# A change to a kernel

A Trainium2 kernel in raw Bass. Each change is traced through the code before it is run; then its result is given, and at the end why.

## The inputs

From the reference program:

~~~python
D_MODEL = 1024
BATCH = 1
SEQ = 512
DEPTH = 2
PLE_DIM = 256
N_EVEN = (DEPTH + 1) // 2
N_ODD = DEPTH // 2
RG_WIDTH = 512
RG_BLOCKS = 8
RG_BLOCK = RG_WIDTH // RG_BLOCKS
RG_CONV = 4
RG_C = 8.0
ML_HEADS = 4
ML_HEAD_DIM = 128
ML_WIDTH = ML_HEADS * ML_HEAD_DIM
ML_CONV = 4
ML_CHUNK = 64
HY_IN = 2 * RG_WIDTH + 4 * ML_WIDTH + 2 * ML_HEADS
HY_MIX = RG_WIDTH + ML_WIDTH
AT_HEADS = 16
AT_KV_HEADS = 4
AT_HEAD_DIM = 64
WINDOW = 128
ROPE_THETA = 10000.0
AT_QKV = (AT_HEADS + 2 * AT_KV_HEADS) * AT_HEAD_DIM
FF_DIM = 3 * D_MODEL
FF_CONV = 3
EPS = 1e-6
N_MIXERS = 4
MACARON_W = 0.5
D_FF = 2816
ROPE_BASE = 10000.0
REL_BUCKETS = 32
REL_MAX_DIST = 128
MLA_HEADS = 16
MLA_Q_RANK = 384
MLA_KV_RANK = 256
MLA_NOPE = 64
MLA_ROPE = 32
MLA_V = 64
MLA_Q_BLOCK = 128
RWKV_HEAD = 64
RWKV_HEADS = D_MODEL // RWKV_HEAD
RWKV_DECAY_LORA = 64
RWKV_A_LORA = 64
RWKV_GATE_LORA = 160
RWKV_GN_EPS = 64e-5
MOBA_HEADS = 16
MOBA_HEAD_DIM = D_MODEL // MOBA_HEADS
MOBA_BLOCK = 256
def setup_inputs(seed=0):
    out = dict(first_inputs(seed))
    for name, value in second_inputs(seed + 1).items():
        if name != "x":
            out[name + "_2"] = value
    return out
def setup_inputs(seed=0):
    import zlib
    import numpy as np
    out = dict(_drawn_inputs(seed))
    spreads = {}
    factors = {'norm_ple': 4.528,
     'rg_b_a': 8.0,
     'rg_b_x': 8.0,
     'ml_conv_b': 6.232,
     'at_q_norm': 8.0,
     'at_k_norm': 8.0,
     'at_sinks': 4.555,
     'ff_conv_b': 3.777,
     'mla_q_norm_2': 8.0,
     'mla_kv_norm_2': 4.984,
     'rwkv_wd1_2': 5.166,
     'rwkv_wd2_2': 4.75,
     'rwkv_a0_2': 4.839,
     'rwkv_gn_w_2': 12.382,
     'rwkv_gn_b_2': 29.003,
     'rwkv_k_k_2': 2.773,
     'rwkv_r_k_2': 3.326}
    for name, (base, spread) in spreads.items():
        noise = np.random.default_rng([zlib.crc32(name.encode()), seed]).standard_normal(out[name].shape)
        drawn = base * np.exp(spread * noise) if base else spread * noise
        out[name] = jnp.asarray(drawn.astype(out[name].dtype))
    for name, factor in factors.items():
        out[name] = (out[name] * factor).astype(out[name].dtype)
    return out
~~~

## The kernel

This version passes the check below. Parts that the changes do not touch are left out, as marked.

~~~python
from contextlib import ExitStack
import numpy as np
import concourse.bass as bass
from concourse import mybir
F32 = mybir.dt.float32
I32 = mybir.dt.int32
ALU = mybir.AluOpType
ACT = mybir.ActivationFunctionType
AX = mybir.AxisListType.X
P = 128
T = 512
NB = T // P
DB = 1024 // P
RING = 3
TILE = 16
# ... lines 16 to 20 left out
LORA_G = 160
DECAY = float(np.exp(-0.5))
STAGES = []
def stage(name, products, smalls, blocks):
    STAGES.append((name, products, smalls, blocks))
# ... lines 26 to 53 left out
stage("mla", 0, 0, 0)
stage("mla_out", DB, 0, DB * DB)
second_ffn(8)
# ... lines 57 to 64 stand in the diff
def starts():
    at, m, s, w = {}, 0, 0, 0
    for name, products, smalls, blocks in STAGES:
        at[name] = (m, s, w)
# ... lines 69 to 71 left out
AT = starts()
# ... lines 73 to 78 left out
PARTS_TAKEN = ("P6", "P7", "P5", "P4", "P3")
HY_PARTS = {"conv": (0, 96), "gates": (160, 8), "v": (168, 32), "o": (128, 32), "g": (96, 32)}
HY_PRODUCTS = {"conv": 0, "gates": 12, "v": 14, "o": 18, "g": 22}
# ... lines 82 to 87 stand in the diff
def stream():
    tiles, place, skipped, plain = [], {}, 0, None
    for name, _, _, blocks in STAGES:
        w, n = AT[name][2], int("".join(c for c in name if c.isdigit()) or -1)
        if name == f"up{n}" and n in QUARTERED:
            for p in range(QUARTERED[n]):
                of = []
# ... lines 95 to 101 left out
            plain = None
        elif name == f"down{n}" and n in DOWNS:
# ... lines 104 to 108 left out
            plain = None
        else:
            order = range(blocks)
            if name == "hy_in":
# ... lines 113 to 119 stand in the diff
                place[w + b] = (len(tiles) - 1, plain)
                at, of = w + b + skipped, tiles[-1][1]
# ... lines 122 to 131 stand in the diff
    return tiles, place
STREAM, PLACE = stream()
TILE_OF = {what: n for n, (what, _) in enumerate(STREAM) if what}
QUARTER_TILES = {what: g for g, what in enumerate(TILE_OF)}
# ... lines 136 to 145 stand in the diff
    return sum(len(pieces(t)) for t in range(n % RING, n + 1, RING))
def plain_tiles(n):
    return sum(what is None for what, _ in STREAM[:n + 1])
def part_order():
    part, taken, copied = {}, {}, {}
    for n, ff in QUARTERED.items():
        up, down, tiles = f"up{n}", f"down{n}", len(chunks(ff))
# ... lines 153 to 195 left out
VAT, NV = {}, 0
for _name, _n in VECTORS.items():
# ... lines 198 to 205 stand in the diff
    NC += _n
def constants():
# ... lines 208 to 216 left out
    turn = np.zeros((P, P))
    for j in range(64, 96):
        turn[j + 16 if j < 80 else j - 16, j] = -1.0 if j < 80 else 1.0
# ... lines 220 to 229 stand in the diff
    c["sel"] = sel.reshape(P, 512)
    k = np.arange(2 * P)
# ... lines 232 to 240 stand in the diff
        def sb(name, *shape):
            return ctx.enter_context(nc.sbuf_tensor(name, [P, *shape], F32))
        names = {}
        def S(name):
            if name not in names:
                names[name] = ctx.enter_context(nc.semaphore(name))
            return names[name]
        X = sb("residual", DB, T)
        H = sb("normed", DB, T)
        A = sb("area_a", 24, T)
        B = sb("area_b", 24, T)
        ring = sb("weight_ring", RING, TILE * P)
        TM = sb("temporary", 4, T)
        SQ = sb("squares", 2, T)
        RB = sb("rstd", T)
        PT = sb("per_layer_input", 2, T)
        D = sb("area_d", 10, T)
# ... lines 258 to 263 stand in the diff
        SC = D[:, 5:8, :].rearrange("p a t -> p (a t)")
        SA = D[:, 8:10, :]
        bank = [ctx.enter_context(nc.psum_tensor(f"bank{b}", [P, T], F32)) for b in range(8)]
        def vec(name, j):
            return V[:, VAT[name] + j, :]
        def const(name, j=0, n=P):
            return C[:, CAT[name] + j * n:CAT[name] + (j + 1) * n]
        product_full, small_full = S("product_full"), S("small_full")
        product_done = [S(f"product_done{b}") for b in range(4)]
        small_done = [S(f"small_done{b}") for b in range(4)]
        def pbank(m):
            return bank[m % 4]
        def sbank(s):
            return bank[4 + s % 4]
        def full(eng, m):
            eng.wait_ge(product_full, m + 1)
        def done(eng, m):
            eng.wait_ge(product_done[m % 4], m // 4 + 1)
        def sfull(eng, s):
            eng.wait_ge(small_full, s + 1)
        def sdone(eng, s):
            eng.wait_ge(small_done[s % 4], s // 4 + 1)
# ... lines 286 to 358 left out
        def hy_in(what, j=0):
            return AT["hy_in"][0] + HY_PRODUCTS[what] + j
        HY_SMALL = {}
        for what, heads in (("rg", range(8)), ("columns", (0,)), ("rows", range(8)), ("scores", (0, 1)), ("sums", (0,)),
                            ("scores", (2,)), ("sums", (1,)), ("square", (0,)), ("scores", (3,)), ("sums", (2,)),
                            ("square", (1,)), ("sums", (3,)), ("square", (2, 3))):
# ... lines 365 to 367 left out
        def hy_small(what, hd=0, part=0):
# ... lines 369 to 378 left out
        def at_columns(what, w):
            o = 16 * ("max", "sum", "sink", "one").index(what) + 4 * (w % 4)
            return SM[:, o:o + 4]
        def at_scores(v):
            return AT["at"][0] + v
# ... lines 384 to 393 stand in the diff
        MLAG = 3
        def mla_scores(u):
# ... lines 396 to 405 left out
        STEPS = [(c, g) for c in range(NB) for g in range(4)]
        HEAD = 64
        low_scratch = nc.dram_tensor("low_scratch", (P, 64 * P), F32).ap()
        inverse_scratch = nc.dram_tensor("inverse_scratch", (2, 2, P, 1024), F32).ap()
        def rw_in(what, j=0):
            return AT["rw_in"][0] + RW_PRODUCTS[what] + (2 * j if what in ("w2", "a2") else j)
        def rw_in_small(what, j):
            return AT["rw_in"][1] + {"spread": 0, "low": 8, "bonus": 40}[what] + j
        def mixed_with(what, k):
            place = ("k", "w1", "a1", "g", "v", "r").index(what)
            return 2 * DB + 2 * k + place - 1 if what in ("a1", "g") else DB * place + k + 1
        KEY_SUMS, KEY_NORM = bank[4][:, 0:64], D[:, 9, 416:480]
        def chunk(c):
            return slice(c * P, (c + 1) * P)
        def by_head(x):
            return x.rearrange("p (e t) -> p e t", t=P)
# ... lines 422 to 433 left out
        LOW32 = D[:, 2, :]
# ... lines 435 to 440 left out
        TOK = [flat[:, 768 * q:768 * q + 768].rearrange("p (b t) -> p b t", t=P) for q in range(2)]
        Z = D[:, 5, 256:512].rearrange("p (z v) -> p z v", v=HEAD)
        U = D[:, 9, 256:512].rearrange("p (e v) -> p e v", v=HEAD)
        START = [D[:, 0, 256 * q:256 * q + 256].rearrange("p (b t) -> p b t", t=P) for q in range(2)]
        STATE = RB[:, :].rearrange("p (j v) -> p j v", v=HEAD)
# ... lines 446 to 458 stand in the diff
            for k in range(DB):
                sp.dma_start(X[:, k, :], X_T[k * P:(k + 1) * P, :]).then_inc(S(f"x_landed{k}"), 16)
            sp.dma_start(C[:, :], io["constants"]).then_inc(S("constants_landed"), 16)
            tiles = io["weights"]
            rw_tile = PLACE[AT["rw_in"][2] + RW_PARTS["k"][0]][0]
            def store_low(g):
                for c in range(NB):
# ... lines 466 to 468 left out
                    sp.dma_start(low_scratch[:, n * T:(n + 1) * T], staging(n)).then_inc(S(f"low_stored{n % 2}"), 16)
# ... lines 470 to 484 left out
            def load_step(i):
# ... lines 486 to 493 left out
                for n, into in ((0, D32), (1, D32T)):
                    for b in range(4):
# ... lines 496 to 498 left out
                        sp.dma_start(by_head(into[i % 2])[rows, :, rows], source).then_inc(S(f"step_landed{i % 2}"), 16)
                n = NB * g + c
                sp.dma_start(LOW_T[i % 2], low_scratch[:, n * T:(n + 1) * T]).then_inc(S(f"step_landed{i % 2}"), 16)
            for n, (_, _) in enumerate(STREAM):
# ... lines 503 to 516 left out
                if n >= RING:
                    before = STREAM[n - RING][0]
                    if before is None:
# ... lines 520 to 528 stand in the diff
                sp.wait_ge(S("result_ready"), k + 1)
                sp.dma_start(io["out"][k * P:(k + 1) * P, :], H[:, k, :]).then_inc(S("result_stored"), 16)
            sp.wait_ge(S("result_stored"), 16 * DB)
        @block.gpsimd
        def _(po):
# ... lines 534 to 539 left out
            po.dma_start(PT[:, :, :], io["p"][0]).then_inc(S("p0_landed"), 16)
            for h in range(4):
                for j in range(NB):
                    po.wait_ge(S("ml_exp"), 4 * h + j + 1)
                    w = B[:, 12 + 4 * (h % 2) + j, j * P:(j + 1) * P]
                    po.tensor_tensor(w, w, const("upto"), ALU.mult).then_inc(S("ml_masked"), 1)
# ... lines 546 to 570 left out
            po.dma_start(PT[:, :, :], io["p"][1]).then_inc(S("p1_landed"), 16)
# ... lines 572 to 595 left out
            def invert(h, steps):
# ... lines 597 to 606 left out
                for j in range(31):
                    below, upto = 31 - j, j + 1
                    part = rank_one[:, 0:below * upto].rearrange("p (t s) -> p t s", s=upto)
# ... lines 610 to 612 left out
                    po.tensor_tensor(part, column, row, ALU.mult).then_inc(S("inverse_step"), 1)
# ... lines 614 to 620 left out
            by_token = KEY_NORM.rearrange("p (t h) -> p t h", h=16)
            po.wait_ge(S("key_rstd"), 1)
            for j in range(DB):
                if j >= 2:
                    sfull(po, rw_in_small("spread", j - 2))
# ... lines 626 to 639 stand in the diff
        def _(pe):
            at = {"m": 0, "s": 0, "w": 0, "free_inc": 0, "open": 0}
            def mm(out, lhsT, rhs, start, stop, inc=None):
                i = pe.matmul(out, lhsT, rhs, start=start, stop=stop)
                if inc is not None:
                    i.then_inc(inc, 1)
                elif at["free_inc"]:
                    i.then_inc(tile_used, at["free_inc"])
                    at["free_inc"] = 0
            def weight(n=1):
                w = at["w"]
                tile, b = PLACE[w]
                assert PLACE[w + n - 1] == (tile, b + n - 1)
                if b == 0:
                    at["free_inc"], at["open"] = at["free_inc"] + at["open"], 1
                    tile_landed(pe, tile)
                at["w"] = w + n
                return ring[:, tile % RING, b * P:(b + n) * P]
            def product():
                m = at["m"]
                at["m"] += 1
                if m >= 4:
                    pe.wait_ge(product_done[m % 4], m // 4)
                return m
            def small():
                s = at["s"]
                at["s"] += 1
                if s >= 4:
                    pe.wait_ge(small_done[s % 4], s // 4)
                return s
            def begin(name):
# ... lines 671 to 677 stand in the diff
                    pe.wait_ge(small_done[3], at["s"] // 4)
                if n in (3, 6):
                    fill(norm_bank, T, T)
# ... lines 681 to 709 left out
            def token_major(rhs_of, kb, cols, ready):
                ms = []
# ... lines 712 to 742 left out
            def part(out, left, right, ni, begins, ends, ready=None):
# ... lines 744 to 747 left out
            def quarter(what, name, p, ni, i0, source, sums, begins, ends, ready=None):
# ... lines 749 to 860 left out
            def square_sum(hd):
                s = small()
                pe.wait_ge(S("ml_square"), hd + 1)
                mm(sbank(s)[:, :], const("ones"), SQ[:, hd % 2, :], True, True, small_full)
# ... lines 865 to 909 left out
            def square_sum(j):
                s = small()
                pe.wait_ge(S("at_square"), j + 1)
                mm(sbank(s)[:, :], const("halves"), SQ[:, j % 2, :], True, True, small_full)
# ... lines 914 to 1082 left out
            def spread(j):
                s = small()
                pe.wait_ge(S("key_widened"), j + 1)
                for t in range(NB):
                    mm(sbank(s)[:, t * P:(t + 1) * P], SQ[:, j % 2, t * P:(t + 1) * P],
                       const("ident"), True, True, small_full if t == NB - 1 else None)
# ... lines 1089 to 1130 left out
            for j in range(8):
                ms = [product(), product()]
# ... lines 1133 to 1167 left out
            def low64(i):
# ... lines 1169 to 1180 left out
            def to_z(i):
                c, g = STEPS[i]
                ms = [product(), product()]
# ... lines 1184 to 1188 left out
            def to_y(i):
                c, g = STEPS[i]
                ms = [product(), product()]
# ... lines 1192 to 1194 left out
                for n, left in enumerate((B, A)):
                    for b in range(2):
                        for half in range(2):
                            rows, j, o = slice(64 * half, 64 * half + 64), 2 * g + b, (2 * n + b) * P
                            mm(pbank(ms[half])[:, o:o + P], left[rows, 8 + j, chunk(c)], A[rows, j, chunk(c)], True, True,
                               product_full if n and b else None)
            def token_values(i):
# ... lines 1202 to 1209 stand in the diff
                for n, x in enumerate((B, A)):
                    for b in range(2):
                        q = 2 * n + b
                        t = pe.transpose(pbank(m)[:, q * P:(q + 1) * P], x[:, 8 + 2 * g + b, chunk(c)], const("ident"))
                t.then_inc(product_full, 1)
# ... lines 1215 to 1256 left out
            def state(i):
                tok = TOK[i % 2]
                s = small()
                done(pe, RW_PRODUCT["keys", i])
                halves = slice(0, 64), slice(64, P)
                for b in range(2):
                    for half, rows in enumerate(halves):
                        mm(sbank(s)[rows, 64 * b:64 * b + 64], tok[:, b, rows], U[:, 2 * half + b, :], True, False)
# ... lines 1265 to 1270 stand in the diff
            to_y(0)
            low64(0)
# ... lines 1273 to 1275 left out
            for i in range(16):
# ... lines 1277 to 1283 left out
                u(i)
                if more:
# ... lines 1286 to 1335 stand in the diff
                        (lambda k: done(pe, gn_gate(k))) if j == 0 else settled)
            norm_sum(11)
# ... lines 1338 to 1342 left out
        def _(act):
            count = {"n": 0}
            def a(out, in_, func, **kw):
                return act.activation(out, in_, func, **kw)
            def own(i):
                count["n"] += 1
                i.then_inc(S("scalar_step"), 1)
                act.wait_ge(S("scalar_step"), count["n"])
            def took(i, m):
                i.then_inc(product_done[m % 4], 1)
            def stook(i, s):
                i.then_inc(small_done[s % 4], 1)
            def square(n, i):
# ... lines 1356 to 1364 left out
                a(SQ[:, i % 2, :], X[:, k, :], ACT.Square).then_inc(S("square_ready"), 1)
            def norm(n, first=0):
# ... lines 1367 to 1373 left out
                a(ROOT, norm_bank[:, 0:NB], ACT.Sqrt, scale=1 / 1024, bias=vec("eps", 0)).then_inc(S("norm_root"), 1)
                for k in range(1, DB if 6 <= n < 12 else 0):
                    act.wait_ge(S("normed_scaled"), (DB - 1) * (n - 6) + k)
                    a(H[:, k, :], H[:, k, :], ACT.Identity, bias=MODS[:, 24 * (n - 6) + k, :]).then_inc(S("normed_ready"), 1)
            def ada_load(g):
# ... lines 1379 to 1382 left out
                act.dma_start(w[:, 0:k * P], io["weights"][b // TILE][:, b % TILE * P:]).then_inc(ada_landed[g % 2], 16)
                act.dma_start(w[:, k * P:24 * P], io["weights"][b // TILE + 1][:, 0:(24 - k) * P])\
                    .then_inc(ada_landed[g % 2], 16)
            def up_gelu(n, layer):
# ... lines 1387 to 1392 left out
                for p in range(FF1):
# ... lines 1394 to 1396 left out
                    a(copy_of("p1", p), part_bank("P1"), ACT.Identity).then_inc(part_copied, 1)
# ... lines 1398 to 1563 left out
            def up_silu(n):
# ... lines 1565 to 1574 left out
                tiles = len(chunks(ff))
                for q in range(DB // 2):
# ... lines 1577 to 1579 left out
                    a(copy_of("p1", q), part_bank("P1"), ACT.Identity).then_inc(part_copied, 1)
# ... lines 1581 to 1590 left out
            for j in range(5):
# ... lines 1592 to 1596 left out
                a(SQ[:, j % 2, :], B[:, 16 + j, :], ACT.Square).then_inc(S("mla_square"), 1)
# ... lines 1598 to 1608 left out
            scale = float(96 ** -0.5)
            for w in range(8 * NB + MLAG - 1):
                for half in range(2):
                    if w < 8 * NB:
# ... lines 1613 to 1616 left out
                        a(mla_probs(u), mla_scores(u)[:, 0:(n + 1) * P], ACT.Exp, scale=scale,
                          bias=mla_columns("max", w)[:, half:half + 1],
                          accum_out=mla_columns("sum", w)[:, half:half + 1]).then_inc(S("mla_exp"), 1)
# ... lines 1620 to 1632 left out
            for j in range(DB + 1):
# ... lines 1634 to 1637 left out
                if j >= 1:
# ... lines 1639 to 1641 left out
                    a(SQ[:, (j - 1) % 2, :], B[:, j - 1, :], ACT.Square).then_inc(S("kk_square"), 1)
# ... lines 1643 to 1647 left out
            a(KEY_NORM, KEY_NORM, ACT.Sqrt).then_inc(S("key_root"), 1)
            for j, (out, rows) in enumerate(((PT[:, 0, :], P), (PT[0:32, 1, :], 32))):
# ... lines 1650 to 1655 stand in the diff
                    full(act, m)
                    took(a(B[:, first + j, :], pbank(m)[:, :], ACT.Sigmoid, bias=vec(name, j)), m)
# ... lines 1658 to 1689 left out
            def start(i):
                act.wait_ge(S("rw_carried"), i - 3)
# ... lines 1692 to 1695 left out
                        .then_inc(S("rw_start"), 1)
            def token_major_copies(i):
# ... lines 1698 to 1712 stand in the diff
            for i, (c, g) in enumerate(STEPS):
                s = RW_SMALL["z", i]
                sfull(act, s)
                stook(a(Z, sbank(s)[:, 0:256].rearrange("p (z v) -> p z v", v=HEAD), ACT.Identity), s)
                if i + 1 < 16:
# ... lines 1718 to 1737 stand in the diff
        @block.vector
        def _(dve):
# ... lines 1740 to 1742 left out
            ts, tt, stt = dve.tensor_scalar, dve.tensor_tensor, dve.scalar_tensor_tensor
            def own(i):
                count["n"] += 1
                i.then_inc(S("vector_step"), 1)
                dve.wait_ge(S("vector_step"), count["n"])
            def took(i, m):
                i.then_inc(product_done[m % 4], 1)
            def stook(i, s):
                i.then_inc(small_done[s % 4], 1)
            def norm(n, gain, shift=None, out=None, between=None):
                dve.wait_ge(S("norm_root"), n + 1)
                dve.reciprocal(RSTD, ROOT).then_inc(S("rstd_ready"), 1)
# ... lines 1755 to 1766 left out
            def add_square(n, i):
                if 1 <= i < 6:
# ... lines 1769 to 1771 left out
                    tt(RB[:, :], SQ[:, 0, :] if i == 1 else RB[:, :], SQ[:, i % 2, :], ALU.add).then_inc(S("squares_added"), 1)
# ... lines 1773 to 1792 left out
            def ada_half(layer, h):
# ... lines 1794 to 1799 left out
                for k in range(4 * (h % 2), 4 * (h % 2) + 4):
                    part, c = w[:, k:24:DB, :], SM[:, 80 + k:81 + k]
# ... lines 1802 to 1813 left out
                def gated(p):
                    dve.wait_ge(S("gelu_ready"), done_taps + p + 1)
                    tt(A[:, p, :], GATE, upper_of(p), ALU.mult).then_inc(part_taken, 1)
# ... lines 1817 to 1970 left out
            def gated(hd):
                sdone(dve, hy_small("sums", hd, 0))
                sdone(dve, hy_small("square", hd))
                own(dve.reciprocal(TM[:, 1, :], TM[:, 1, :]))
                own(stt(TM[:, 2, :], A[:, hd, :], vec("ml_norm", hd), TM[:, 1, :], ALU.mult, ALU.mult))
                done(dve, hy_in("o", hd))
                tt(B[:, hd, :], TM[:, 2, :], A[:, 8 + hd, :], ALU.mult).then_inc(S("y_ml"), 1)
# ... lines 1978 to 2104 left out
                def gated(p):
                    part_is_copied(dve, name, p, "act")
                    part_is_taken(dve, name, p, "P3")
                    tt(A[:, p, :], GATE, UPPER, ALU.mult).then_inc(part_taken, 1)
                    if p % 2:
                        part_is_taken(dve, name, p, "MUL")
                        hidden_sum(ff, p // 2)
# ... lines 2112 to 2182 left out
            for j0, n, name in ((0, 3, "mla_q_norm"), (3, 2, "mla_kv_norm")):
# ... lines 2184 to 2186 left out
                for j in range(n):
                    b = B[:, 16 + j0 + j, :]
                    stt(b, b, vec(name, j), t, ALU.mult, ALU.mult).then_inc(S("mla_normed"), 1)
# ... lines 2190 to 2196 left out
            tt(kr, kr, TM[64:96, 2, :], ALU.add).then_inc(S("mla_key"), 1)
# ... lines 2198 to 2213 left out
            scale = float(96 ** -0.5)
            for w in range(8 * NB + MLAG + 1):
                if w < 8 * NB:
                    n, most = w % NB, mla_columns("max", w)
                    for half in range(2):
                        u = 2 * w + half
# ... lines 2220 to 2226 stand in the diff
                if 1 <= w <= 8 * NB:
                    dve.wait_ge(S("mla_exp"), 2 * w)
                    dve.reciprocal(mla_columns("one", w - 1), mla_columns("sum", w - 1)).then_inc(S("mla_one_over"), 1)
# ... lines 2230 to 2253 left out
            for j in range(DB):
                done(dve, rw_in("k", j))
                ts(B[:, j, :], A[:, 8 + j, :], vec("rwkv_k_k", j), None, ALU.mult).then_inc(S("kk_raw"), 1)
# ... lines 2257 to 2265 left out
            dve.reciprocal(KEY_NORM, KEY_NORM).then_inc(S("key_rstd"), 1)
# ... lines 2267 to 2285 left out
            def scaled(j):
# ... lines 2287 to 2292 left out
                tt(B[:, 8 + j, :], B[:, 8 + j, :], TM[:, j % 2, :], ALU.mult).then_inc(S("rw_scaled"), 1)
# ... lines 2294 to 2302 left out
            dve.memset(TM[:, :, :], 0.0).then_inc(S("blocks_cleared"), 1)
# ... lines 2304 to 2308 left out
            def bonus(j):
# ... lines 2310 to 2324 left out
            def each(m):
                return m.unsqueeze(1).to_broadcast([P, 4, P])
# ... lines 2327 to 2333 stand in the diff
                stook(tt(D64, by_head(D32[i % 2])[0:64, :, 0:64], sbank(s)[0:64, 0:256].rearrange("p (e t) -> p e t", t=64),
                         ALU.add), s)
# ... lines 2336 to 2354 left out
            def carry(i):
                c, g = STEPS[i]
                sdone(dve, RW_SMALL["state", i - 4])
# ... lines 2358 to 2363 stand in the diff
            to_y(0)
            inverse64(0)
            for i, (c, g) in enumerate(STEPS):
# ... lines 2367 to 2377 left out
                s = RW_SMALL["u", i]
                sfull(dve, s)
# ... lines 2380 to 2413 stand in the diff
            add_quartered("down11", 5)
            norm(12, lambda k: vec("final_g", k), out=S("result_ready"))
# ... lines 2416 to 2423 left out
def _gate_up(w, half):
    order = np.arange(2 * half).reshape(2, half // P, P).transpose(1, 0, 2).reshape(-1)
    return _blocks(w[:, order])
def _weights(i):
    hy, at = i["hy_w_in"][0], i["at_w_qkv"][0]
# ... lines 2429 to 2432 left out
        own = np.concatenate([_gate_up(i["ff_w_up"][l], 3072), _blocks(i["ff_w_down"][l])]).reshape(24, 24, P, P)
# ... lines 2434 to 2466 left out
def _vectors(i):
    def cols(a):
        return np.asarray(a, np.float32).reshape(-1, P).T
    b = i["hy_b_in"][0]
    gates = np.zeros((P, 2), np.float32)
# ... lines 2472 to 2486 left out
    half = np.float32(10000.0) ** (-np.arange(32, dtype=np.float32) * np.float32(2.0 / 64))
# ... lines 2488 to 2492 left out
    return np.concatenate([v[n] for n in VECTORS], axis=1)[:, :, None].astype(np.float32, copy=False)
# ... lines 2494 to 2501 left out
def kernel(**inputs):
# ... lines 2503 to 2523 left out
    for name, a in arrays.items():
        dt = I32 if name == "positions" else F32
        io[name] = nc.dram_tensor(f"in_{name}_dram", a.shape, dt, kind="ExternalInput").ap()
    io["out"] = nc.dram_tensor("out_dram", (1024, T), F32, kind="ExternalOutput").ap()
# ... lines 2528 to 2530 left out
~~~

## The check

Each version is built for the chip and then run in the instruction-level simulator with its race detector on. The run must end, and the outputs must be finite and agree with the reference within bounds. A version can fail by a data race, a semaphore race, a deadlock, NaN or inf, wrong values, a read of memory that it has not written, or a refusal by the build. The simulator fills memory that was never written with NaN and refuses most reads of bytes that still belong to an earlier tile.

## Change 1, to the kernel above

~~~diff
--- before.py
+++ after.py
@@ -57,8 +57,8 @@
 second_ffn(9)
 stage("norm10", 0, 0, 0)
 stage("rw_in", 24 + 2 + 16 + 2, 8 + 32 + 8, 24 * DB + 2 * DB + 16 + 2 * DB)
-stage("rw", 7 * 16, 8 * 16, 0)
-stage("rw_g", 8 + 1, 16, 16)
+stage("rw", 7 * 16 - 4, 8 * 16 - 4 + 15, 0)
+stage("rw_g", 8, 1 + 8, 16)
 stage("rw_out", DB, 0, DB * DB)
 second_ffn(11)
 stage("norm12", 0, 0, 0)
@@ -82,6 +82,7 @@
 RW_PARTS = {"k": (64, 64), "w1": (192, 8), "a1": (200, 8), "g": (208, 16), "w2": (224, 8), "a2": (232, 8),
             "v": (128, 64), "r": (0, 64)}
 RW_PRODUCTS = {"k": 0, "w1": 8, "a1": 9, "g": 10, "w2": 12, "a2": 13, "v": 28, "r": 36}
+GATE_BLOCKS = [8 * h + b for h in range(2) for b in (0, 2, 4, 6, 1, 3, 5, 7)]
 LOW_BESIDE = {2: 0, 3: 1, 4: 2, 5: 3}
 def chunks(ff):
     return [(k, min(8, ff - k)) for k in range(0, ff, 8)]
@@ -113,7 +114,14 @@
                 order = [b for first, n_blocks in HY_PARTS.values() for b in range(first, first + n_blocks)]
             if name == "rw_in":
                 order = [b for first, n_blocks in RW_PARTS.values() for b in range(first, first + n_blocks)]
+            if name == "rw_g":
+                order = GATE_BLOCKS
             for b in order:
+                quarter = b % 8 // 2 if name == "rw_g" and b % 2 else None
+                if quarter:
+                    place[w + b] = (len(tiles) - 1, plain - 1)
+                    tiles[-1][1].append((plain - 1, 1, w + b + skipped, quarter))
+                    continue
                 if plain is None or plain == TILE:
                     tiles.append((None, []))
                     plain = 0
@@ -122,10 +130,11 @@
                 if name in ("down1", "down4"):
                     i = b + 2 * FF1 * DB
                     at = AT[f"up{n}"][2] + skipped + 48 * (i // 24) + i % 24
-                if of and of[-1][2] + of[-1][1] == at and not (name == "rw_in" and b == RW_PARTS["a2"][0]):
+                if quarter is None and of and len(of[-1]) == 3 and of[-1][2] + of[-1][1] == at \
+                        and not (name == "rw_in" and b == RW_PARTS["a2"][0]):
                     of[-1] = (of[-1][0], of[-1][1] + 1, of[-1][2])
                 else:
-                    of.append((plain, 1, at))
+                    of.append((plain, 1, at) if quarter is None else (plain, 1, at, quarter))
                 plain += 1
             if name in ("down1", "down4"):
                 skipped += FFN_BLOCKS
@@ -136,10 +145,10 @@
 QUARTER_NAMES = list(TILE_OF)
 def pieces(n):
     out = []
-    for a, length, w in STREAM[n][1]:
+    for a, length, w, *quarter in STREAM[n][1]:
         while length:
             k = min(length, TILE - w % TILE)
-            out.append((a, k, w // TILE, w % TILE))
+            out.append((a, k, w // TILE, w % TILE, *quarter))
             a, length, w = a + k, length - k, w + k
     return out
 def landings(n):
@@ -198,8 +207,7 @@
     VAT[_name] = NV
     NV += _n
 CONSTS = {"ident": 128, "ones": 128, "halves": 128, "turn": 128, "turn_mla": 128, "upto": 128,
-          "before_t": 128, "before": 128, "level": 7 * 128, "level0_t": 128, "sel": 512,
-          "band": 256, "causal": 512, "pick": 4 * NB}
+          "before_t": 128, "level5": 128, "centre": 128, "heads": 64, "of_heads": 256, "sel": 512, "band": 256, "causal": 128, "pick": 4 * NB}
 CAT, NC = {}, 0
 for _name, _n in CONSTS.items():
     CAT[_name] = NC
@@ -220,10 +228,14 @@
     c["turn_mla"] = turn
     c["upto"] = (i[:, None] <= i[None, :]) * 1.0
     c["before_t"] = (i[:, None] < i[None, :]) * 1.0
-    c["before"] = (i[:, None] > i[None, :]) * 1.0
-    c["level"] = np.concatenate([((i[:, None] >> n) % 2 == 1) * ((i[None, :] >> n) == (i[:, None] >> n) - 1)
-                                 for n in range(7)], axis=1) * 1.0
-    c["level0_t"] = c["level"][:, :P].T
+    c["level5"] = ((i[:, None] >> 5) % 2 == 1) * ((i[None, :] >> 5) == (i[:, None] >> 5) - 1) * 1.0
+    c["centre"] = c["ident"] - c["halves"] / 64
+    heads, of_heads = np.zeros((P, 2, 32)), np.zeros((P, 2, P))
+    for q in range(2):
+        for e in range(2):
+            heads[64 * e:64 * e + 64, q, 2 * q + e] = 1.0
+            of_heads[2 * q + e::32, q, 64 * e:64 * e + 64] = 1.0
+    c["heads"], c["of_heads"] = heads.reshape(P, 64), of_heads.reshape(P, 256)
     sel = np.zeros((P, 4, P))
     for h in range(4):
         sel[h, h, :] = 1.0
@@ -232,9 +244,7 @@
     band = (k[None, :] > i[:, None]) & (k[None, :] <= i[:, None] + P)
     c["band"] = np.where(band, 0.0, -1e30)
     c["pick"] = np.broadcast_to(np.eye(NB).reshape(1, 4 * NB), (P, 4 * NB))
-    causal = np.zeros((P, 512))
-    causal[:, 384:] = np.where(i[None, :] <= i[:, None], 0.0, -1e30)
-    c["causal"] = causal
+    c["causal"] = np.where(i[None, :] <= i[:, None], 0.0, -1e30)
     return np.concatenate([c[n] for n in CONSTS], axis=1).astype(np.float32)
 def build(nc, io):
     with ExitStack() as ctx:
@@ -258,6 +268,8 @@
         RW = D[:, 0:5, :]
         V = sb("vector_columns", NV, 1)
         C = sb("constant_matrices", NC)
+        SQY = sb("step_squares", 2, P)
+        GV = sb("group_variances", T)
         MODS = sb("modulations", 144, 1)
         GS = sb("modulated_gains", 48, 1)
         SM = sb("small_columns", 96)
@@ -384,10 +396,9 @@
         def at_small(what, v):
             return AT["at"][1] + AT_ORDER[what, v]
         def gn_small(what, j):
-            return AT["rw_g"][1] + {"mean": 0, "spread": 8}[what] + j
+            return AT["rw_g"][1] + {"sum": 0, "spread": 1}[what] + j
         def gn_gate(j):
-            return AT["rw_g"][0] + j + (j >= 2)
-        GN_SUMS, GN_RSTD = AT["rw_g"][0] + 2, D[:, 9, 416:480]
+            return AT["rw_g"][0] + j
         def at_in_small(what, b):
             s = AT["at_in"][1]
             return s + ((2 * b - 1 if b else 0) if what == "sum" else 2 * b + 2 - (b == 11))
@@ -446,13 +457,15 @@
         RW_SMALL, RW_PRODUCT = {}, {}
         for i in range(-1, 16):
             for what, step in (("low32", i + 1), ("z", i), ("inv32", i + 1), ("inv32_t", i + 1), ("u", i),
-                               ("low64", i + 1), ("state", i), ("inv64_t", i + 1)):
+                               ("low64", i + 1), ("state", i if i < 12 else -1), ("inv64_t", i + 1),
+                               ("sum", i if i < 15 else -1)):
                 if 0 <= step < 16:
                     RW_SMALL[what, step] = AT["rw"][1] + len(RW_SMALL)
             for what, step in (("to_z0", i + 1), ("to_z1", i + 1), ("to_y0", i + 1), ("to_y1", i + 1), ("y", i),
-                               ("values", i + 1), ("keys", i + 1)):
+                               ("values", i + 1), ("keys", i + 1 if i + 1 < 12 else -1)):
                 if 0 <= step < 16:
                     RW_PRODUCT[what, step] = AT["rw"][0] + len(RW_PRODUCT)
+        RW_SMALL["sum", 15] = gn_small("sum", 0)
         block = ctx.enter_context(nc.Block())
         @block.sync
         def _(sp):
@@ -520,9 +533,11 @@
                         sp.wait_ge(tile_used, plain_tiles(n - RING))
                     else:
                         part_is_full(sp, *before, "P4")
-                for at, k, tile, place in pieces(n):
+                for at, k, tile, place, *quarter in pieces(n):
                     lower = n == rw_tile + 6 and at == 8
                     rows, of = (slice(64, P), slice(0, 64)) if lower else (slice(0, P), slice(0, P))
+                    for r in quarter:
+                        rows, of = slice(32 * r, 32 * r + 32), slice(0, 32)
                     sp.dma_start(ring[rows, n % RING, at * P:(at + k) * P], tiles[tile][of, place * P:(place + k) * P])\
                         .then_inc(landed[n % RING], 16)
             for k in range(DB):
@@ -626,14 +641,11 @@
                 po.tensor_copy(SQ[:, j % 2, :].rearrange("p (t h f) -> p t h f", h=2, f=64),
                                by_token[:, :, 2 * j:2 * j + 2].unsqueeze(3).to_broadcast([P, NB, 2, 64]))                    .then_inc(S("key_widened"), 1)
             invert(1, invert(0, 0))
-            by_token = GN_RSTD.rearrange("p (t h) -> p t h", h=16)
-            po.wait_ge(S("gn_rstd"), 1)
+            po.wait_ge(S("gn_shifted"), DB)
             for j in range(DB):
-                if j >= 2:
-                    sfull(po, gn_small("spread", j - 2))
-                po.tensor_copy(SQ[:, j % 2, :].rearrange("p (t h f) -> p t h f", h=2, f=64),
-                               by_token[:, :, 2 * j:2 * j + 2].unsqueeze(3).to_broadcast([P, NB, 2, 64]))\
-                    .then_inc(S("gn_widened"), 1)
+                y = TM[:, j % 4, :]
+                po.wait_ge(S("gn_scaled"), j + 1)
+                po.tensor_tensor(y, y, B[:, 16 + j, :], ALU.add).then_inc(S("gn_added"), 1)
             full(po, AT["rw_out"][0])
             weight_sums_of(11)
         @block.tensor
@@ -671,7 +683,7 @@
                 assert (at["m"], at["s"], at["w"]) == AT[name], (name, at, AT[name])
             def fill(out, *widths):
                 for n in widths:
-                    pe.matmul(out[:, 0:n], const("ident"), C[:, CAT["level"]:CAT["level"] + n], start=True, stop=True)
+                    pe.matmul(out[:, 0:n], const("ident"), C[:, CAT["sel"]:CAT["sel"] + n], start=True, stop=True)
             def norm_sum(n):
                 begin(f"norm{n}")
                 if at["s"] >= 4:
@@ -1202,8 +1214,8 @@
                 c, g = STEPS[i]
                 m = product()
                 for b in range(2):
-                    t = pe.transpose(pbank(m)[:, b * P:(b + 1) * P], A[:, 16 + 2 * g + b, chunk(c)], const("ident"))
-                t.then_inc(product_full, 1)
+                    mm(pbank(m)[:, b * P:(b + 1) * P], A[:, 16 + 2 * g + b, chunk(c)], const("centre"), True, True,
+                       product_full if b else None)
             def token_keys(i):
                 c, g = STEPS[i]
                 m = product()
@@ -1265,6 +1277,13 @@
                     for half, rows in enumerate(halves):
                         mm(sbank(s)[rows, 64 * b:64 * b + 64], tok[:, 2 + b, rows], tok[:, 4 + b, rows], False, True,
                            small_full if half and b else None)
+            def square_sum(i):
+                s = small()
+                pe.wait_ge(S("gn_square"), i + 1)
+                for b in range(2):
+                    j = 2 * STEPS[i][1] + b
+                    rows = slice(32 * (j % 4), 32 * (j % 4) + 32)
+                    mm(sbank(s)[rows, 0:P], const("heads", j // 4, 32), SQY[:, b, :], True, True, small_full if b else None)
             low32(0)
             to_z(0)
             inverse32(0)
@@ -1286,50 +1305,39 @@
                     to_y(i + 1)
                     low64(i + 1)
                 y(i)
-                state(i)
+                if i < 12:
+                    state(i)
                 if more:
                     token_values(i + 1)
                     inverse64(i + 1)
-                    token_keys(i + 1)
+                    if i + 1 < 12:
+                        token_keys(i + 1)
+                    square_sum(i)
             begin("rw_g")
-            for half in range(2):
-                for i in range(12, 16):
-                    done(pe, RW_PRODUCT["y", i])
-            def mean(j):
-                s = small()
-                mm(sbank(s)[:, :], const("halves"), A[:, j, :], True, True, small_full)
-            def gate(j):
-                m = product()
-                for k in range(2):
-                    rows = P if k == 0 else LORA_G - P
-                    mm(pbank(m)[:, :], weight()[0:rows, :], PT[0:rows, k, :], k == 0, k == 1, product_full if k else None)
-            mean(0)
-            mean(1)
-            gate(0)
-            gate(1)
-            sums = product()
-            for j in range(DB):
-                pe.wait_ge(S("gn_square"), j + 1)
-                for t in range(NB):
-                    mm(pbank(sums)[:, 16 * t + 2 * j:16 * t + 2 * j + 2], SQ[:, j % 2, t * P:(t + 1) * P],
-                       const("halves")[:, 0:P:64], True, True,
-                       None if t < NB - 1 else S("gn_summed") if j < DB - 1 else product_full)
-                if j + 2 < DB:
-                    mean(j + 2)
-            gate(2)
-            def spread(j):
-                s = small()
-                pe.wait_ge(S("gn_widened"), j + 1)
-                for t in range(NB):
-                    mm(sbank(s)[:, t * P:(t + 1) * P], SQ[:, j % 2, t * P:(t + 1) * P],
-                       const("ident"), True, True, small_full if t == NB - 1 else None)
-            spread(0)
-            spread(1)
-            for j in range(DB):
-                if j + 3 < DB:
-                    gate(j + 3)
-                if j + 2 < DB:
-                    spread(j + 2)
+            w0 = at["w"]
+            def gates(h):
+                ms = [product() for r in range(4)]
+                for r in range(4):
+                    at["w"] = w0 + 8 * h + 2 * r
+                    mm(pbank(ms[r])[:, :], weight(), PT[:, 0, :], True, False)
+                at["w"] = w0 + 8 * h + 1
+                w = weight()
+                pe.wait_ge(S("gate_rows_copied"), 48)
+                for r in range(4):
+                    rows = slice(32 * r, 32 * r + 32)
+                    mm(pbank(ms[r])[:, :], w[rows, :], PT[rows, 1, :], False, True, product_full)
+            def spreads(h):
+                ss = [small() for r in range(4)]
+                pe.wait_ge(S("gn_rstd"), 2)
+                for r in range(4):
+                    rows = slice(32 * r, 32 * r + 32)
+                    mm(sbank(ss[r])[:, :], const("of_heads", h)[rows, :], GV[rows, :], True, True, small_full)
+            gates(0)
+            square_sum(15)
+            spreads(0)
+            gates(1)
+            spreads(1)
+            at["w"] = AT["rw_out"][2]
             begin("rw_out")
             for j in range(DB):
                 project(lambda k: B[:, k, :], DB,
@@ -1650,6 +1658,9 @@
                 m = rw_in("g", j)
                 full(act, m)
                 took(a(out, pbank(m)[0:rows, :], ACT.Sigmoid), m)
+            done(act, rw_in("g", 1))
+            for r in range(1, 4):
+                act.dma_start(PT[32 * r:32 * r + 32, 1, :], PT[0:32, 1, :]).then_inc(S("gate_rows_copied"), 16)
             for j in range(DB):
                 for what, first, name in (("w2", 16, "rwkv_w0"), ("a2", 8, "rwkv_a0")):
                     m = rw_in(what, j)
@@ -1698,15 +1709,18 @@
                 m = RW_PRODUCT["values", i]
                 full(act, m)
                 took(a(TOK[i % 2][:, 4:6, :], pbank(m)[:, 0:256].rearrange("p (b t) -> p b t", t=P), ACT.Identity), m)
-                m = RW_PRODUCT["keys", i]
-                full(act, m)
-                took(a(TOK[i % 2][:, 0:4, :], by_head(pbank(m)[:, :]), ACT.Identity), m)
+                if i < 12:
+                    m = RW_PRODUCT["keys", i]
+                    full(act, m)
+                    took(a(TOK[i % 2][:, 0:4, :], by_head(pbank(m)[:, :]), ACT.Identity), m)
             def low64_copy(i):
                 s = RW_SMALL["low64", i]
                 sfull(act, s)
                 if i:
                     sfull(act, RW_SMALL["inv64_t", i - 1])
                 stook(a(LOW64, sbank(s)[64:128, 0:256].rearrange("p (e t) -> p e t", t=64), ACT.Identity), s)
+            def gn_root(cols):
+                a(GV[:, cols], GV[:, cols], ACT.Sqrt, scale=1 / 64, bias=vec("gn_eps", 0)).then_inc(S("gn_root"), 1)
             act.wait_ge(S("inverse_stored"), 32)
             low64_copy(0)
             token_major_copies(0)
@@ -1718,20 +1732,24 @@
                     if STEPS[i + 1][0]:
                         start(i + 1)
                     low64_copy(i + 1)
+                if i < DB:
+                    sdone(act, rw_in_small("bonus", i))
+                    a(B[:, 16 + i, :], B[:, 16 + i, :], ACT.Identity, bias=vec("rwkv_gn_b", i)).then_inc(S("gn_shifted"), 1)
+                if i == 15:
+                    a(SM[:, 62:63], vec("gn_eps", 0), ACT.Sqrt)
+                    act.wait_ge(S("gn_sum"), 12)
+                    gn_root(slice(0, 3 * P))
                 m = RW_PRODUCT["y", i]
                 full(act, m)
-                took(a(A[:, 2 * g:2 * g + 2, chunk(c)], pbank(m)[:, 0:256].rearrange("p (b t) -> p b t", t=P),
-                       ACT.Identity), m)
+                if i:
+                    sfull(act, RW_SMALL["sum", i - 1])
+                y = pbank(m)[:, 0:256].rearrange("p (b t) -> p b t", t=P)
+                a(SQY[:, :, :], y, ACT.Square).then_inc(S("gn_square"), 1)
+                took(a(A[:, 2 * g:2 * g + 2, chunk(c)], y, ACT.Identity), m)
                 if i + 1 < 16:
                     token_major_copies(i + 1)
-            a(SM[:, 62:63], vec("gn_eps", 0), ACT.Sqrt)
-            for j in range(DB):
-                act.wait_ge(S("gn_centred"), j + 1)
-                if j >= 2:
-                    act.wait_ge(S("gn_summed"), j - 1)
-                a(SQ[:, j % 2, :], A[:, j, :], ACT.Square).then_inc(S("gn_square"), 1)
-            full(act, GN_SUMS)
-            took(a(GN_RSTD, pbank(GN_SUMS)[:, 0:64], ACT.Sqrt, scale=1 / 64, bias=vec("gn_eps", 0)), GN_SUMS)
+            act.wait_ge(S("gn_sum"), 16)
+            gn_root(slice(3 * P, T))
             norm(11)
             up_silu(11)
             norm(12, 6)
@@ -2220,7 +2238,7 @@
                         scores = mla_scores(u)[:, 0:(n + 1) * P]
                         own_keys = scores[:, n * P:(n + 1) * P]
                         dve.wait_ge(S("mla_scored"), u + 1)
-                        own(tt(own_keys, own_keys, C[:, CAT["causal"] + 384:CAT["causal"] + 512], ALU.add))
+                        own(tt(own_keys, own_keys, const("causal"), ALU.add))
                         i = dve.tensor_reduce(most[:, half:half + 1], scores, AX, ALU.max)
                         own(i)
                     ts(most, most, -scale, None, ALU.mult).then_inc(S("mla_minus_max"), 1)
@@ -2327,7 +2345,7 @@
             def low32(i):
                 s = RW_SMALL["low32", i]
                 sfull(dve, s)
-                stook(tt(by_head(LOW32), by_head(sbank(s)[:, :]), each(const("level", 5)), ALU.mult), s)
+                stook(tt(by_head(LOW32), by_head(sbank(s)[:, :]), each(const("level5")), ALU.mult), s)
             def inverse32(i):
                 s = RW_SMALL["inv32", i]
                 sfull(dve, s)
@@ -2358,6 +2376,17 @@
                 for b in range(2):
                     st = ts(STATE[:, 2 * g + b, :], STATE[:, 2 * g + b, :], CARRY[:, 2 * g + b, c:c + 1], None, ALU.mult)
                 st.then_inc(S("rw_carried"), 1)
+            def group_sum(i):
+                c, g = STEPS[i]
+                s = RW_SMALL["sum", i]
+                rows = slice(64 * (g % 2), 64 * (g % 2) + 64)
+                v, part = GV[rows, chunk(c)], sbank(s)[rows, 0:P]
+                sfull(dve, s)
+                if g >= 2:
+                    dve.wait_ge(S("gn_sum"), i - 1)
+                (tt(v, v, part, ALU.add) if g >= 2 else dve.tensor_copy(v, part)).then_inc(S("gn_sum"), 1)
+                dve.wait_ge(S("gn_sum"), i + 1)
+                dve.memset(SM[:, 61:62], 0.0).then_inc(small_done[s % 4], 1)
             low32(0)
             to_z(0)
             inverse32(0)
@@ -2380,34 +2409,41 @@
                 stook(dve.tensor_copy(U, sbank(s)[:, 0:256].rearrange("p (e v) -> p e v", v=HEAD)), s)
                 if more:
                     to_y(i + 1)
-                s = RW_SMALL["state", i]
-                sfull(dve, s)
-                part = sbank(s)[:, 0:P].rearrange("p (b v) -> p b v", v=HEAD)
-                st = STATE[:, 2 * g:2 * g + 2, :]
-                if c:
-                    dve.wait_ge(S("rw_carried"), i - 3)
-                    i_ = tt(st, st, part, ALU.add)
-                else:
-                    i_ = dve.tensor_copy(st, part)
-                stook(i_, s)
+                if i < 12:
+                    s = RW_SMALL["state", i]
+                    sfull(dve, s)
+                    part = sbank(s)[:, 0:P].rearrange("p (b v) -> p b v", v=HEAD)
+                    st = STATE[:, 2 * g:2 * g + 2, :]
+                    if c:
+                        dve.wait_ge(S("rw_carried"), i - 3)
+                        i_ = tt(st, st, part, ALU.add)
+                    else:
+                        i_ = dve.tensor_copy(st, part)
+                    stook(i_, s)
                 if more:
                     inverse64(i + 1)
+                    group_sum(i)
+            dve.wait_ge(S("gn_root"), 1)
+            dve.reciprocal(GV[:, 0:3 * P], GV[:, 0:3 * P]).then_inc(S("gn_rstd"), 1)
+            group_sum(15)
+            dve.wait_ge(S("gn_root"), 2)
+            dve.reciprocal(GV[:, 3 * P:T], GV[:, 3 * P:T]).then_inc(S("gn_rstd"), 1)
+            def gated(j):
+                dve.wait_ge(S("gn_added"), j + 1)
+                full(dve, gn_gate(j))
+                took(tt(B[:, j, :], TM[:, j % 4, :], pbank(gn_gate(j))[:, :], ALU.mult), gn_gate(j))
+            for i in range(12, 16):
+                done(dve, RW_PRODUCT["y", i])
             for j in range(DB):
-                s = gn_small("mean", j)
+                s = gn_small("spread", j)
                 sfull(dve, s)
-                stook(stt(A[:, j, :], sbank(s)[:, :], -1 / 64, A[:, j, :], ALU.mult, ALU.add), s)
-                sdone(dve, s)
-                dve.memset(SM[:, 61:62], 0.0).then_inc(S("gn_centred"), 1)
-            done(dve, GN_SUMS)
-            dve.reciprocal(GN_RSTD, GN_RSTD).then_inc(S("gn_rstd"), 1)
-            for j in range(DB):
-                y, s = TM[:, j % 2, :], gn_small("spread", j)
-                sfull(dve, s)
-                stook(stt(y, A[:, j, :], vec("rwkv_gn_w", j), sbank(s)[:, :], ALU.mult, ALU.mult), s)
-                sdone(dve, s)
-                own(stt(y, y, vec("rwkv_gn_b", j), B[:, 16 + j, :], ALU.add, ALU.add))
-                full(dve, gn_gate(j))
-                took(tt(B[:, j, :], y, pbank(gn_gate(j))[:, :], ALU.mult), gn_gate(j))
+                stt(TM[:, j % 4, :], A[:, j, :], vec("rwkv_gn_w", j), sbank(s)[:, :], ALU.mult, ALU.mult)\
+                    .then_inc(S("gn_scaled"), 1)
+                dve.wait_ge(S("gn_scaled"), j + 1)
+                dve.memset(SM[:, 61:62], 0.0).then_inc(small_done[s % 4], 1)
+                if j:
+                    gated(j - 1)
+            gated(DB - 1)
             add_gated("rw_out", 4)
             norm2(11, 5)
             up_silu(11)
~~~

### Trace

1. The hunks in order.
- `stage("rw", 7*16-4, 8*16-4+15, 0)` and `stage("rw_g", 8, 1+8, 16)`: counts of products and smalls.
- `GATE_BLOCKS`, `stream()`, `pieces()`: an odd gate block becomes a 32-row quarter, four to one ring slot.
- `CONSTS` and `constants()`: `before`, `level`, `level0_t` go, and `level5`, `centre`, `heads`, `of_heads` come in. `causal` shrinks to 128.
- New SBUF: `SQY` (2 x 128) and `GV` (512).
- `gn_small`, `gn_gate`, and the `RW_SMALL` / `RW_PRODUCT` schedules, with `RW_SMALL["sum", 15]` placed in `rw_g`.
- SP loads quarters to `rows = slice(32*r, 32*r+32)`.
- GpSimd: the widening is replaced by an add on TM after `gn_scaled`.
- PE: `fill` reads `sel`; `token_values` uses `centre`; `square_sum`, `gates`, `spreads` are new.
- ACT: DMA of the PT rows, shift of B[16+i], square of y, `gn_root`.
- DVE: `causal` and `level5` names, `group_sum`, reciprocals, a new final loop with `gated`.

2. Do the counts match? Smalls in `rw`: seven kinds of 16 is 112, plus 12 states, plus 15 sums, 139; the constant is 128-4+15 = 139. Products: six kinds of 16 plus 12 keys is 108 = 112-4. In `rw_g`, products are 4+4 = 8 and smalls are 1 + 4 + 4 = 9. `at["w"]` is set to `AT["rw_out"][2]` before `begin("rw_out")`. The counts agree.

3. Space: constants lose 128+896+128+384 = 1536 words and gain 128+128+64+256 = 576, a net of -960 words, or -3840 bytes. `SQY` and `GV` add 1024 + 2048 bytes. The total falls by 768 bytes.

4. Are the quarters placed correctly? For h=0 the order is 0,2,4,6,1,3,5,7. Block 1 has quarter 0, which is falsy, so it takes a new slot and is appended with a fourth field 0. Blocks 3, 5, 7 take `plain - 1` and quarters 1, 2, 3. SP unpacks `*quarter`, and source rows 0:32 hold the 160-128 = 32 real rows. Block 8 follows an entry of length 4, so the `len(of[-1]) == 3` test starts a new piece. PE reads `PLACE[w0+8h+1]` once and slices `w[rows, :]`. A tile that opens on that block is opened once. This holds.

5. Is the centring right? `centre` is ident minus halves/64, a symmetric map along the value dimension. The recurrence acts on values linearly from the other side, so y comes out centred, if `halves` is the block of ones per 64 (its construction is in left-out lines). The bonus comes from B[16+j], outside the token copies.

6. The group sums. For i=0, g=0: j=0,1 write rows 0:32 and 32:64. For g=1 rows 64:128; for g=2, j=4,5 return to rows 0:64 with `heads` q=1. `group_sum` copies at g<2 and adds at g>=2 after `gn_sum >= i-1`. All 32 rows of each quadrant are written, zeros included, so the root sees eps and the reciprocal is finite. Quadrant starts 0/32/64/96 are legal tile positions in the Trainium skill's TensorE page. SQY reuse: ACT waits `sfull(RW_SMALL["sum", i-1])` before overwriting. The PSUM sum bank is released by the memset after `gn_sum >= i+1`. These are closed.

7. `gn_root(0:384)` at i=15 waits `gn_sum` 12, while `group_sum(12..14)` writes columns 384 on. DVE's first reciprocal waits `gn_root` 1. PE's last sum waits `gn_square` 16, given by ACT at y(15), which needs only y(15) and sum 14, both already issued. No cycle up to `spreads(0)`.

8. PT rows: ACT waits `done(act, rw_in("g", 1))`, then three DMAs give 48, and `gates` waits for 48. Closed.

9. Can the eight gates pass through four product banks? Call the first gate G. `gates(0)` takes G..G+3 and fills them. PE then runs `square_sum(15)`, `spreads(0)` (spread 0 to 3), and `gates(1)`. That starts with `ms = [product() for r in range(4)]`, so PE waits `product_done[m % 4] >= m // 4` for G+4..G+7. The wait for G+7 needs G+3 taken. Only after that come the matmuls of `gates(1)` and then `spreads(1)`.

10. Who takes G+3? Only `gated(3)`: `took(tt(B[:, j, :], TM..., pbank(gn_gate(j))...), gn_gate(j))`. The DVE loop by hand: j=0 waits spread 0 and scales, no gated. j=1: spread 1, then gated(0). j=2: gated(1). j=3: spread 3, then gated(2). j=4: first `sfull(dve, gn_small("spread", 4))`, then the scaling, then `if j: gated(j - 1)`, which is gated(3).

11. Can that wait be met by another increment? With S the first small of `rw_g`, spread 4 is S+5, so DVE needs `small_full >= S+6`. After `spreads(0)` the semaphore stands at S+5 (sum 15 and four spreads). The next small is issued in `spreads(1)`, behind `gates(1)` on the same PE queue. So DVE waits for spread 4, PE waits for gated(3), and gated(3) stands behind DVE's wait. No other printed line increments that `product_done` bank for G+3; a look at GpSimd finds `gn_added`, which increments neither semaphore.

12. Is the alignment of G relevant? No: G+3 and G+7 share a bank for any G, and `product_done` counts one per product. Would earlier products of the bank supply a spare count? They supply exactly (G+3)//4, and (G+7)//4 is one more. The cycle is closed.

13. Remaining places, briefly: TM slots are rewritten after four trips behind gated(j-4) on DVE; `fill` reads 512 columns of `sel`, which is 512 wide; the `causal` reader uses `const("causal")`.

14. Ranking: steps 2 to 8 show no earlier fault, and the cycle of steps 9 to 11 does not depend on timing. The forecast is that the run stops in `rw_g`, PE in `gates(1)` and DVE at spread 4.

Verdict before the run: it deadlocks (chance of passing: 3 in 100).

### Result

The version deadlocked.

~~~text
DeadlockException: Deadlock detected!
simulate(): machine quiescent with 43 timeline(s) still parked — deadlock:
  core 0 I-1047: parked on SemWait { wait: SyncWait { sync_type: semaphore, id: 113, ant_name: Some("tile_used"), wait_mode: sem_ge_imm, wait_value: Some(90), wait_reg: None }, receive_overhead_ns: 0 }
  core 0 I-14103: parked on SemWait { wait: SyncWait { sync_type: semaphore, id: 105, ant_name: Some("product_done3"), wait_mode: sem_ge_imm, wait_value: Some(87), wait_reg: None }, receive_overhead_ns: 29 }
  core 0 I-18186: parked on SemWait { wait: SyncWait { sync_type: semaphore, id: 102, ant_name: Some("product_done0"), wait_mode: sem_ge_imm, wait_value: Some(89), wait_reg: None }, receive_overhead_ns: 4 }
  core 0 I-24963: parked on SemWait { wait: SyncWait { sync_type: semaphore, id: 101, ant_name: Some("small_full"), wait_mode: sem_ge_imm, wait_value: Some(361), wait_reg: None }, receive_overhead_ns: 7 }
[cut]
~~~

## Trying a fix

Steps 9 to 11 found this fault. `product_done3` at 87 fits PE's wait for product 351, step 9's G+7; `small_full` at 361 fits DVE's wait for small 360, spread 4. `product_done0` and `tile_used` are likely followers. Issuing `spreads(1)` before `gates(1)` breaks the cycle, needing only spreads 0 to 3 released.

~~~diff
--- before.py
+++ after.py
@@ -1336,6 +1336,6 @@
             square_sum(15)
             spreads(0)
+            spreads(1)
             gates(1)
-            spreads(1)
             at["w"] = AT["rw_out"][2]
             begin("rw_out")
~~~

DVE releases spreads 0 to 3 using only gates 0 to 2, so `spreads(1)` can issue. DVE then scales spread 4 and runs `gated(3)`, which frees the last bank for `gates(1)`; `gated(4)` follows. Counts, weight order and space stay the same, and every spread matmul carries its own increment. The risk is a fault after this point that the deadlock hid, in the final loop, the packed gate rows or the values, partly behind left-out lines. Chance of passing: 80 in 100.

The patched version passed the check.

The run confirms that the cycle is gone and that no later fault stops the check; the patched version was not run on a chip. The patch cures the fault. The release of spread 3 needs gates 0 and 1 only, not gate 2: its memset stands ahead of `gated(2)` in trip 3. The patch gives up issuing `gates(1)` ahead of `spreads(1)`, and keeps the batches of four. DVE's loop was another place: `gated(j - 1)` ahead of `sfull(dve, s)` would take gate 3 before the wait for spread 4. That was not run.

## Why change 1 failed

The deciding rule comes from the code: a wait holds everything behind it on its queue, so two queues stop for good when the release that each waits for stands behind the wait of the other. The Trainium skill's TensorE page lets only LDWEIGHTS move ahead, so a chip would hang too; not run. The original kernel was protected by alternating `gate(j + 3)` with `spread(j + 2)`.

The trace in hindsight. The forecast was right, and steps 9 to 11 decided it. Step 12's point that earlier products leave no spare count holds as well.

Step 7 is false where it says that ACT's increment of `gn_square` to 16 "needs only y(15) and sum 14". At i = 15 ACT first passes `act.wait_ge(S("gn_sum"), 12)` on the same queue, a count that `group_sum(11)` supplies, so the conclusion of no cycle there stands.

Step 5 rested on left-out lines for `halves` and the recurrence. The patched version keeps that code and passed, which settles the doubt for the simulator.

To carry over. When a change batches PE work that takes all the banks of a ring, follow the consumer's loop to the trip that frees the last bank, and check that no wait before that release needs work that PE issues behind its own wait for that bank.
